# A change to a kernel

A Trainium2 kernel in Tile for eight cores. Each change is traced through the code before it is run; then its result is given, and at the end why.

## The inputs

From the reference program:

~~~python
D_MODEL = 2048
BATCH = 1
SEQ = 256
DEPTH = 2
CHUNK = 64
N_MIXERS = 2
N_HEADS = 16
HEAD_DIM = D_MODEL // N_HEADS
Q_BLOCK = 128
SGU_CHUNK = 128
SGU_WIDTH = D_MODEL
SGU_GROUPS = 16
SGU_GROUP_DIM = SGU_WIDTH // SGU_GROUPS
D_FF = 4 * D_MODEL
N_FOX = (DEPTH + 1) // 2
N_SGU = DEPTH // 2
EPS = 1e-6
NEG_INF = -1e30
kernel_name = "fox_gmlp_interleaved_hybrid"
_drawn_inputs = setup_float32
def setup_float32(seed: int = 0) -> dict:
    key = jax.random.key(0)
    ks = jax.random.split(key, 20)
    f32 = jnp.float32
    d_in = D_MODEL ** -0.5
    x = jax.random.normal(ks[0], (BATCH, SEQ, D_MODEL), f32)
    g_mix = 1.0 + 0.05 * jax.random.normal(ks[1], (DEPTH, D_MODEL), f32)
    g_mlp = 1.0 + 0.05 * jax.random.normal(ks[2], (DEPTH, D_MODEL), f32)
    fox_w_in = d_in * jax.random.normal(ks[3], (N_FOX, D_MODEL, 3 * D_MODEL + N_HEADS), f32)
    fox_b_f = jnp.linspace(2.0, 6.0, N_HEADS, dtype=f32)[None, :] + 0.1 * jax.random.normal(ks[4], (N_FOX, N_HEADS), f32)
    fox_g_q = 1.0 + 0.05 * jax.random.normal(ks[5], (N_FOX, HEAD_DIM), f32)
    fox_g_k = 1.0 + 0.05 * jax.random.normal(ks[6], (N_FOX, HEAD_DIM), f32)
    fox_w_out = d_in * jax.random.normal(ks[7], (N_FOX, D_MODEL, D_MODEL), f32)
    sgu_w_in = d_in * jax.random.normal(ks[8], (N_SGU, D_MODEL, 2 * SGU_WIDTH), f32)
    sgu_b_in = 0.02 * jax.random.normal(ks[9], (N_SGU, 2 * SGU_WIDTH), f32)
    sgu_g_v = 1.0 + 0.05 * jax.random.normal(ks[10], (N_SGU, SGU_GROUPS, SGU_GROUP_DIM), f32)
    sgu_w_s = 0.5 * SGU_CHUNK ** -0.5 * jax.random.normal(ks[11], (N_SGU, SGU_GROUPS, SGU_CHUNK, SGU_CHUNK), f32)
    sgu_b_s = 1.0 + 0.1 * jax.random.normal(ks[12], (N_SGU, SGU_GROUPS, SGU_CHUNK), f32)
    sgu_w_out = SGU_WIDTH ** -0.5 * jax.random.normal(ks[13], (N_SGU, SGU_WIDTH, D_MODEL), f32)
    mlp_w1 = d_in * jax.random.normal(ks[14], (DEPTH, D_MODEL, D_FF), f32)
    mlp_w2 = 0.5 * D_FF ** -0.5 * jax.random.normal(ks[15], (DEPTH, D_FF, D_MODEL), f32)
    return {"x": x, "g_mix": g_mix, "g_mlp": g_mlp,
            "fox_w_in": fox_w_in, "fox_b_f": fox_b_f, "fox_g_q": fox_g_q, "fox_g_k": fox_g_k, "fox_w_out": fox_w_out,
            "sgu_w_in": sgu_w_in, "sgu_b_in": sgu_b_in, "sgu_g_v": sgu_g_v, "sgu_w_s": sgu_w_s, "sgu_b_s": sgu_b_s, "sgu_w_out": sgu_w_out,
            "mlp_w1": mlp_w1, "mlp_w2": mlp_w2}
def setup_float32(seed=0):
    import zlib
    import numpy as np
    out = dict(_drawn_inputs(seed))
    spreads = {}
    factors = {'fox_g_q': 3.941, 'fox_g_k': 4.481, 'sgu_b_in': 5.017, 'sgu_g_v': 6.966}
    for name, (base, spread) in spreads.items():
        noise = np.random.default_rng([zlib.crc32(name.encode()), seed]).standard_normal(out[name].shape)
        drawn = base * np.exp(spread * noise) if base else spread * noise
        out[name] = __import__('jax').numpy.asarray(drawn.astype(out[name].dtype))
    for name, factor in factors.items():
        out[name] = (out[name] * factor).astype(out[name].dtype)
    return out
def setup_inputs():
    return {k: jnp.asarray(v).astype(jnp.bfloat16) for k, v in setup_float32(0).items()}
~~~

## The kernel

This version passes the check below.

~~~python
import concourse.bass as bass
from concourse import mybir
from concourse.masks import make_identity
BF = mybir.dt.bfloat16
F32 = mybir.dt.float32
AF = mybir.ActivationFunctionType
OP = mybir.AluOpType
AX = mybir.AxisListType
RG = [list(range(8))]
ALL = ("core_a", "core_b", "hbm")
P = 128
D = 2048
KT = 16
EPS = 1e-6
NEG = -1e30
DEPTH_DMA = 4
def input_shard_spec():
    return {
        "g_mlp": (None, ALL),
        "fox_b_f": (None, ALL),
        "fox_w_out": (None, None, ALL),
        "sgu_g_v": (None, ALL, None),
        "sgu_w_s": (None, ALL, None, None),
        "sgu_b_s": (None, ALL, None),
        "sgu_w_out": (None, None, ALL),
        "mlp_w1": (None, None, ALL),
    }
def kernel(tc, ins, outs):
    nc = tc.nc
    with (
        tc.sbuf_pool(name="cst", bufs=1) as cst,
        tc.sbuf_pool(name="wts", bufs=3) as wts,
        tc.sbuf_pool(name="wk", bufs=2) as wk,
        tc.psum_pool(name="acc", bufs=3) as accp,
        tc.psum_pool(name="wm", bufs=1) as wmp,
        tc.psum_pool(name="sm", bufs=4) as smp,
    ):
        def cb(shape, dt, name):
            return cst.tile(shape, dt, name=name)
        ORDER = ["o", "xg1", "a2a0", "xg2", "g", "xg3", "fin"]
        PIECES = [(0, 96), (96, 112), (208, 48)]
        NQ = len(PIECES)
        rbuf = [[cb([P, 8, 256], BF, f"r{i}_{c}") for i in range(3)] for c in range(2)]
        recv = {("fw", 0): cb([P, 8, 2 * KT], BF, "fw")[:]}
        for i, n in enumerate(ORDER):
            for c in range(2):
                t = rbuf[c][2 if n == "fin" else i % 3]
                recv[n, c] = t[:]
                if c == 1 and n == "fin":
                    del recv[n, c]
                    for q, (o, w) in enumerate(PIECES):
                        recv[f"fin{q}", c] = t[:].rearrange("p a b -> p (a b)")[:, 8 * o:8 * (o + w)].rearrange("p (s f) -> p s f", s=8)
                if n.startswith("xg"):
                    del recv[n, c]
                    th = t[:].rearrange("p a b -> p (a b)").rearrange("p (j s f) -> p j s f", j=2, s=8)
                    for j in range(2):
                        recv[f"{n}h{j}", c] = th[:, j]
                    recv["s" + n, c] = cb([P, 8, 2], BF, f"r_s{n}{c}")[:]
        axb = [cb([P, 8, 256], BF, f"ax{i}") for i in range(4)]
        for c in range(2):
            for t in range(4):
                tl = rbuf[c][1 - t][:] if t < 2 else axb[2 * c + t - 2][:]
                recv[f"ax{t}", c] = tl
        dmas = []
        DEP = mybir.DependencyInfo(mybir.DependencyClass.Sync, mybir.DependencyReason.DATA)
        def chain(i, small=False, depth=DEPTH_DMA):
            if len(dmas) >= depth:
                tc.add_manual_dep(i.ins, dmas[-depth].ins.name, DEP, reason="dma depth")
            if not small:
                dmas.append(i)
        x0 = ins["x"][0]
        rows0 = cb([KT, P], BF, "rows0")
        nc.scalar.dma_start(out=rows0[:], in_=ins["g_mix"][0].rearrange("(k p) -> k p", p=P))
        gqk_r = cb([1, 2, P], BF, "gqk_r")
        bf_b = cb([P, 2], BF, "bf_b")
        fwm = cb([P, 2, KT], BF, "fwm")
        xt = []
        for c in range(2):
            xt.append(wk.tile([P, D], BF, name=f"x{c}", tag="b4", bufs=4))
        def load_x(c):
            for h in range(2):
                chain(nc.sync.dma_start(out=xt[c][:, h * 1024:(h + 1) * 1024], in_=x0[c * P:(c + 1) * P, h * 1024:(h + 1) * 1024]))
        load_x(0)
        load_x(1)
        pid = nc.sync.partition_id()
        def group():
            t = wts.tile([P, 4, 4096], BF, name="w", tag="w")
            return t
        pending = []
        PUMP = {
            ("o", 0): 3, ("xg1", 0): 13, ("xg1", 1): 17, ("a2a0", 0): 3, ("xg2", 0): 1, ("sxg2", 0): 13, ("g", 0): 8, ("xg3", 0): 3,
            ("a2a0", 1): 7, ("xg2", 1): 2, ("sxg2", 1): 13, ("g", 1): 4, ("xg3", 1): 1000,
        }
        def release(key, gate):
            pump(PUMP.get(key, 0), gate)
        def pump(n, gate=None):
            for _ in range(min(n, len(pending))):
                i = pending.pop(0)()
                if gate is not None:
                    tc.add_manual_dep(i.ins, gate.ins.name, DEP, reason="dma gate")
                gate = None
        def load_w(t, i, src, nsplit=4, extra=()):
            k, n = src.shape[1], src.shape[2]
            tv = t[:, i, :].rearrange("p (k n) -> p k n", k=k)
            st = k // nsplit
            def piece(j):
                d = nc.sync.dma_start(out=tv[:, j * st:(j + 1) * st, :], in_=src[:, j * st:(j + 1) * st, :])
                chain(d, depth=nsplit - 1 if nsplit > 4 else 4)
                if j < len(extra):
                    chain(nc.sync.dma_start(out=extra[j][0], in_=extra[j][1]), True)
                return d
            for j in range(nsplit):
                pending.append(lambda j=j: piece(j))
            return tv
        wqv = ins["fox_w_in"][0].rearrange("(k p) n -> p k n", p=P)
        g0 = group()
        NR = 8
        rows = cb([NR, P], BF, "rows")
        xs = cb([P, 2, 256], BF, "xs")
        extra = [
            [
                (fwm[:], ins["fox_w_in"][0, bass.ds(pid * 256, 256), 6144:6160].rearrange("(k p) n -> p k n", p=P)),
                (gqk_r[:, 0, :], ins["fox_g_q"][0].unsqueeze(0)),
                (gqk_r[:, 1, :], ins["fox_g_k"][0].unsqueeze(0)),
                (bf_b[:], ins["fox_b_f"][0].partition_broadcast(P)),
            ],
            [
                (rows[0:2, :], ins["g_mlp"][0].rearrange("(k p) -> k p", p=P)),
                (rows[2:4, :], ins["g_mix"][1, bass.ds(pid * 256, 256)].rearrange("(k p) -> k p", p=P)),
                (rows[4:6, :], ins["g_mlp"][1].rearrange("(k p) -> k p", p=P)),
            ],
            [(rows[6:8, :], ins["sgu_b_s"][0])],
        ]
        w_qkv = [load_w(g0, i, wqv[:, :, bass.ds(pid * 256 + 2048 * i, 256)], extra=extra[i], nsplit=4) for i in range(3)]
        pump(12)
        ident = cb([P, P], BF, "ident")
        make_identity(nc, ident[:])
        ones1 = cb([P, 1], BF, "ones1")
        nc.vector.memset(ones1[:], 1.0)
        tl = cb([P, 1], F32, "tl")
        nc.scalar.activation(tl[:], ones1[:], AF.Ln)
        euler = cb([P, 4], F32, "euler")
        nc.vector.memset(euler[:], 2.718281828459045)
        mhalf = cb([P, 4], F32, "mhalf")
        nc.vector.memset(mhalf[:], -0.5)
        ones = cb([P, P], BF, "ones")
        nc.vector.memset(ones[:], 1.0)
        ucum = cb([P, P], BF, "ucum")
        nc.gpsimd.affine_select(out=ucum[:], in_=ones[:], pattern=[[1, P]], compare_op=OP.is_ge, fill=0.0, base=0, channel_multiplier=-1)
        zer = cb([P, P], BF, "zer")
        nc.vector.memset(zer[:], 0.0)
        pidg = nc.gpsimd.partition_id()
        pidv = nc.vector.partition_id()
        mask = cb([P, P], BF, "mask")
        nc.gpsimd.affine_select(out=mask[:], in_=zer[:], pattern=[[-1, P]], compare_op=OP.is_ge, fill=NEG, base=0, channel_multiplier=1)
        rD = float(D) ** 0.5
        rH = float(P) ** 0.5
        wg_ps = wmp.tile([P, 3, P], F32, name="warm")
        warm_ps, gqk_ps = wg_ps[:, 0, :], wg_ps[:, 1:3, :]
        gt0 = cb([P, KT], F32, "gt0")
        gt = cb([P, NR], F32, "gt")
        gqk = cb([P, 2, P], F32, "gqk")
        def warm(n):
            for _ in range(n):
                nc.tensor.matmul(warm_ps, lhsT=ones[:], rhs=ones[:], start=True, stop=True)
        def setup_g0():
            t = smp.tile([P, KT], BF, name="sm_g0", tag="sm")
            nc.tensor.transpose(t[:], rows0[:], ident[0:KT, 0:KT])
            nc.vector.tensor_scalar(gt0[:], t[:], rD, None, OP.mult)
        def setup_gqk():
            nc.tensor.matmul(gqk_ps, lhsT=ones[0:1, :], rhs=gqk_r[:], start=True, stop=True)
            return gqk_ps
        def setup_gqk2(t):
            nc.vector.tensor_scalar(gqk[:, 0, :], t[:, 0, :], rH * float(P) ** -0.5, None, OP.mult)
            nc.vector.tensor_scalar(gqk[:, 1, :], t[:, 1, :], rH, None, OP.mult)
        def setup_gt():
            t = smp.tile([P, NR], BF, name="sm_gt", tag="sm")
            nc.tensor.transpose(t[:], rows[:], ident[0:NR, 0:NR])
            nc.vector.tensor_scalar(gt[:, 0:6], t[:, 0:6], rD, None, OP.mult)
            nc.vector.tensor_copy(gt[:, 6:8], t[:, 6:8])
        w_fo = load_w(g0, 3, ins["fox_w_out"][0].rearrange("(k p) n -> p k n", p=P), nsplit=4)
        gv_b = cb([P, 2, P], BF, "gv_b")
        bin_b = cb([P, 2, 256], BF, "bin_b")
        ws = cb([P, 2, P], BF, "ws")
        sgu_consts = [
            (gv_b[:], ins["sgu_g_v"][0].partition_broadcast(P)),
            (bin_b[:], ins["sgu_b_in"][0].rearrange("(s n) -> s n", s=2)[:, bass.ds(pid * 256, 256)].partition_broadcast(P)),
            (ws[:], ins["sgu_w_s"][0].rearrange("g t s -> t g s")),
        ]
        def load_mlp(l):
            v1 = ins["mlp_w1"][l].rearrange("(k p) n -> p k n", p=P)
            ga = group()
            a = [load_w(ga, t, v1[:, :, t * 256:(t + 1) * 256], nsplit=4 + 4 * l) for t in range(4)]
            gb = group()
            if l == 0:
                v2 = ins["mlp_w2"][0, bass.ds(pid * 1024, 1024)].rearrange("(k p) n -> p k n", p=P)
                return a, [load_w(gb, t, v2[:, :, t * 512:(t + 1) * 512]) for t in range(4)], gb
            v2 = ins["mlp_w2"][1].rearrange("(s t j p) n -> p s t j n", s=8, t=4, j=2)[:, :, :, :, bass.ds(pid * 256, 256)]
            for t in range(4):
                for c in range(8):
                    def piece(t=t, c=c):
                        d = nc.sync.dma_start(out=gb[:, t, c * 512:(c + 1) * 512].rearrange("p (j n) -> p j n", j=2), in_=v2[:, c, t])
                        chain(d, depth=7)
                        return d
                    pending.append(piece)
            return a, gb[:].rearrange("p t (s j n) -> p t s j n", s=8, j=2)
        gvb = cb([P, 2, P], F32, "gvb")
        wsT = cb([P, 2, P], BF, "wsT")
        def setup_sgu():
            nc.vector.tensor_scalar(gvb[:], gv_b[:], rH, None, OP.mult)
            wsT_ps = smp.tile([P, 2, P], BF, name="sm_ws", tag="sm")
            for g in range(2):
                nc.tensor.transpose(wsT_ps[:, g, :], ws[:, g, :], ident[:])
            nc.vector.tensor_copy(wsT[:], wsT_ps[:])
            for g in range(2):
                nc.gpsimd.affine_select(out=wsT[:, g, :], in_=wsT[:, g, :], pattern=[[1, P]], compare_op=OP.is_ge, fill=0.0, base=0, channel_multiplier=-1)
        w_mlp = [load_mlp(0), None]
        siv = ins["sgu_w_in"][0].rearrange("(k p) n -> p k n", p=P)
        gs = group()
        w_si = [None, None]
        for i, sl in enumerate((1, 0)):
            w_si[sl] = load_w(gs, i, siv[:, :, bass.ds(pid * 256 + 2048 * sl, 256)], extra=sgu_consts if i == 0 else ())
        w_so = load_w(gs, 2, ins["sgu_w_out"][0].rearrange("(k p) n -> p k n", p=P))
        w_mlp[1] = load_mlp(1)
        pump(6)
        all_recv = [t[:] for r in rbuf + [axb] for t in r] + [t for k, t in recv.items() if k[0][0] == "s" or k[0] == "fw"]
        kT = cb([P, 2, 256], BF, "kT")
        v_all = cb([P, 2, 256], BF, "v_all")
        sp_all = cb([P, 2, 2, 2], BF, "sp_all")
        res = [None, None]
        with tc.collective(replica_groups=RG, shared_outs=all_recv, sems=len(recv)) as cc:
            sem = {k: cc.sems[i] for i, k in enumerate(recv)}
            def exchange(key, src):
                dst = recv[key]
                if key[0].startswith("a2a"):
                    n = cc.remote_dma_broadcast_einops(dst, src, remote_sem=sem[key], rearrange="R p S f -> S p R f")
                else:
                    n = cc.remote_dma_broadcast_einops(dst, src, remote_sem=sem[key], repeat="R p f -> S p R f")
                cc.wait_inc(sem[key], n, acquire=[dst])
                return dst
            def copy_xs(c):
                nc.gpsimd.tensor_copy(xs[:, c, :], xt[c][:, bass.ds(pidg * 256, 256)])
            def gain_res(c, x, gcol):
                rg = wk.tile([P, 2, P], F32, name=f"rg{c}", bufs=1)
                for j in range(2):
                    nc.scalar.activation(rg[:, j, :], x[:, j, :], AF.Copy, scale=gt[:, gcol + j:gcol + j + 1])
                R["rg", c] = rg
            def stage_res(c):
                t = smp.tile([P, 2, P], BF, name="sm_xr", tag="sm")
                for j in range(2):
                    nc.tensor.transpose(t[:, j, :], xs[:, c, j * P:(j + 1) * P], ident[:])
                xr = wk.tile([P, 2, P], BF, name=f"xr{c}", bufs=1)
                nc.scalar.copy(xr[:], t[:])
                R["xn", c] = xr
                gain_res(c, t, 0)
            def mean_sq(ss, name):
                e = wk.tile([P, 1], F32, name="e" + name)
                nc.vector.tensor_scalar(e[:], ss, D * EPS, None, OP.add)
                return e
            def rsqrt(x, name, n=1):
                r = wk.tile([P, n], F32, name=name)
                nc.gpsimd.tensor_tensor(r[:], x, mhalf[:, 0:n], OP.pow)
                return r
            bulk = []
            busy = []
            R = {}
            def add(g):
                bulk.append(g)
                return g
            def fill(us, w=0.0):
                if busy:
                    return
                busy.append(1)
                while us > 0 and bulk:
                    t = next(bulk[0], None)
                    if t is None:
                        bulk.pop(0)
                    else:
                        us -= t
                busy.pop()
                warm(int(min(us, w) / 0.066))
            def until(g):
                while g in bulk:
                    fill(0.001)
            def run(g):
                for _ in g:
                    pass
            def stage_xs(c):
                ss2 = wk.tile([P, 2], F32, name="ss2")
                junk = w_mlp[0][2][:, 3, 0:2048].rearrange("p (h n) -> p h n", h=2)
                R["ss2", c] = ss2
                for h in range(2):
                    xh = xt[c][:, h * 1024:(h + 1) * 1024]
                    nc.scalar.activation(junk[:, h, :], xh, AF.Square, accum_out=ss2[:, h:h + 1])
            def stage_e(c):
                e = wk.tile([P, 1], F32, name="e0")
                nc.vector.scalar_tensor_tensor(e[:], R["ss2", c][:, 0:1], D * EPS, R["ss2", c][:, 1:2], OP.add, OP.add)
                R["e", c] = e
                R["rs", c] = rsqrt(e[:], "rs0")
                pe = wk.tile([P, 1], F32, name="pe")
                nc.vector.tensor_scalar(pe[:], e[:], P * EPS, None, OP.mult)
                R["pe", c] = pe
            def stage_x(c, nw=0):
                xgT = wk.tile([P, KT, P], BF, name="xgT", tag="b4", bufs=4)
                R["x", c] = xgT
                for b in range(4):
                    t = smp.tile([P, 4, P], BF, name="sm_xt", tag="sm")
                    for j in range(4):
                        k = b * 4 + j
                        nc.tensor.transpose(t[:, j, :], xt[c][:, k * P:(k + 1) * P], ident[:])
                    nc.vector.tensor_tensor(xgT[:, b * 4:b * 4 + 4, :], t[:], gt0[:, b * 4:b * 4 + 4].unsqueeze(2).to_broadcast([P, 4, P]), OP.mult)
                    warm(nw)
                    yield 0.27
            def mm_x(o, xgT, w, t=0.131, nw=0):
                for k in range(KT):
                    nc.tensor.matmul(o, lhsT=xgT[:, k, :], rhs=w[:, k, :], start=(k == 0), stop=(k == KT - 1))
                    if k % 4 == 3:
                        warm(nw)
                    if k < KT - 1:
                        yield t
            z = wk.tile([P, 2, 2], F32, name="z")
            def stage_z(c):
                ps = smp.tile([P, KT], F32, name="sm_z", tag="sm")
                run(mm_x(ps[:], R["x", c], R["fw"]))
                nc.vector.scalar_tensor_tensor(z[:, c, :], ps[:, bass.ds(pidv * 2, 2)], R["rs", c][:], bf_b[:], OP.mult, OP.add)
            def stage_gate_a():
                az = wk.tile([P, 2, 2], F32, name="az")
                nc.vector.scalar_tensor_tensor(az[:], z[:], -1.0, z[:], OP.mult, OP.min)
                mz = wk.tile([P, 2, 2], F32, name="mz")
                nc.vector.tensor_scalar(mz[:], z[:], -1.0, 0.0, OP.mult, OP.max)
                ez = wk.tile([P, 4], F32, name="ez")
                nc.gpsimd.tensor_tensor(ez[:], euler[:], az[:].rearrange("p a b -> p (a b)"), OP.pow)
                R["g"] = (mz, ez)
            def stage_gate_b():
                mz, ez = R["g"]
                lz = wk.tile([P, 2, 2], F32, name="lz")
                nc.scalar.activation(lz[:].rearrange("p a b -> p (a b)"), ez[:], AF.Ln, bias=1.0)
                R["g"] = (mz, lz)
            def stage_sp():
                mz, az = R["g"]
                sp = wk.tile([P, 2, 2], F32, name="sp")
                nc.vector.tensor_tensor(sp[:], mz[:], az[:], OP.add)
                nc.vector.tensor_copy(sp_all[:, :, :, 0], sp[:])
                nc.vector.tensor_tensor(sp_all[:, :, :, 1], sp[:], sp_all[:, :, :, 0], OP.subtract)
            def dummy_exp():
                dm = wk.tile([P, 1], F32, name="dm")
                nc.scalar.activation(dm[:], R["g"][1][:, 0, 0:1], AF.Exp, scale=-1.0)
            def stage_bias(c):
                s = accp.tile([P, 2, 256], F32, name="acc_s", tag="acc")
                for h in range(2):
                    nc.tensor.matmul(s[:, h, c * P:(c + 1) * P], lhsT=ident[:], rhs=mask[:], start=(h == 0), stop=False, skip_group_check=True)
                    for cs in range(c + 1):
                        for part in range(2):
                            l = sp_all[:, cs, h, part:part + 1].to_broadcast([P, P])
                            nc.tensor.matmul(s[:, h, cs * P:(cs + 1) * P], lhsT=l, rhs=ucum[:], start=False, stop=False, skip_group_check=True)
                            if cs < c:
                                nc.tensor.matmul(s[:, h, c * P:(c + 1) * P], lhsT=l, rhs=ones[:], start=False, stop=False, skip_group_check=True)
                return s
            def stage_q(c, i, nw=0):
                ps = accp.tile([P, 2, P], F32, name="acc_qk", tag="acc")
                R["qkp", c, i] = ps
                yield from mm_x(ps[:], R["x", c], w_qkv[i], nw=nw)
                yield 0.131
            def chain_sq(c, i):
                ps = R["qkp", c, i]
                sq = wk.tile([P, 2, P], F32, name="sq")
                s2 = wk.tile([P, 2], F32, name="s2")
                for h in range(2):
                    nc.scalar.activation(sq[:, h, :], ps[:, h, :], AF.Square, accum_out=s2[:, h:h + 1])
                R["s2", c, i] = s2
            def chain_pow(c, i):
                t2 = wk.tile([P, 2], F32, name="t2")
                nc.vector.tensor_scalar(t2[:], R["s2", c, i][:], R["pe", c][:], None, OP.add)
                R["sc2", c, i] = rsqrt(t2[:], "sc2", 2)
                zg = wk.tile([P, 2, P], F32, name="zg")
                nc.vector.tensor_tensor(zg[:], R["qkp", c, i][:], gqk[:, i:i + 1, :].to_broadcast([P, 2, P]), OP.mult)
                R["zg", c, i] = zg
            def chain_mul(c, i):
                qk = wk.tile([P, 2, P], BF, name=f"qk{i}")
                nc.vector.tensor_tensor(qk[:], R["zg", c, i][:], R["sc2", c, i][:].unsqueeze(2).to_broadcast([P, 2, P]), OP.mult)
                R["qk", c, i] = qk
            def stage_qT(c, i):
                qk = R["qk", c, i]
                tp = smp.tile([P, 2, P], BF, name="sm_qkT", tag="sm")
                for h in range(2):
                    nc.tensor.transpose(tp[:, h, :], qk[:, h, :], ident[:])
                if i == 0:
                    qT = wk.tile([P, 2, P], BF, name="qT")
                    nc.vector.tensor_copy(qT[:], tp[:])
                    return qT
                nc.vector.tensor_copy(kT[:, :, c * P:(c + 1) * P], tp[:])
            def stage_v(c, nw=0):
                ps = accp.tile([P, 256], F32, name="acc_v", tag="acc")
                yield from mm_x(ps[:], R["x", c], w_qkv[2], nw=nw)
                nc.scalar.activation(v_all[:, c, :], ps[:], AF.Copy, scale=R["rs", c][:])
                yield 0.131
            def attn_scores(c, qT, s):
                nk = (c + 1) * P
                for h in range(2):
                    nc.tensor.matmul(s[:, h, 0:nk], lhsT=qT[:, h, :], rhs=kT[:, h, 0:nk], start=False, stop=(h == 1), skip_group_check=True)
                nm = wk.tile([P, 2], F32, name="nm")
                nc.vector.tensor_reduce(nm[:], s[:, :, 0:nk], AX.X, OP.max, negate=True)
                p = wk.tile([P, 2, 256], BF, name="p")
                l = wk.tile([P, 2], F32, name="l")
                for h in range(2):
                    nc.scalar.activation(p[:, h, 0:nk], s[:, h, 0:nk], AF.Exp, bias=nm[:, h:h + 1], accum_out=l[:, h:h + 1])
                R["p", c] = (p, l)
            def attn_norm(c):
                p, l = R["p", c]
                nk = (c + 1) * P
                rl = wk.tile([P, 2], F32, name="rl")
                nc.vector.reciprocal(rl[:], l[:])
                for h in range(2):
                    nc.vector.tensor_scalar(p[:, h, 0:nk], p[:, h, 0:nk], rl[:, h:h + 1], None, OP.mult)
                R["p", c] = p
            def attn_pT(c, dve=False):
                p = R["p", c]
                pt = smp.tile([P, 2, 2, P], BF, name="sm_pT", tag="sm")
                for h in range(2):
                    for b in range(c + 1):
                        nc.tensor.transpose(pt[:, h, b, :], p[:, h, b * P:(b + 1) * P], ident[:])
                pT = wk.tile([P, 2, 2, P], BF, name="pT")
                i = (nc.vector.tensor_copy if dve else nc.scalar.copy)(pT[:, :, 0:c + 1, :], pt[:, :, 0:c + 1, :])
                R["pT", c] = pT
                return i
            def attn_o(c):
                pT = R["pT", c]
                o = smp.tile([P, 2, P], F32, name="sm_o", tag="sm")
                for h in range(2):
                    for b in range(c + 1):
                        i = nc.tensor.matmul(o[:, h, :], lhsT=v_all[:, b, h * P:(h + 1) * P], rhs=pT[:, h, b, :], start=(b == 0), stop=(b == c))
                release(("o", c), i)
                oT = wk.tile([P, 256], BF, name="oT")
                nc.scalar.copy(oT[:], o[:].rearrange("p a b -> p (a b)"))
                r = exchange(("o", c), oT[:])
                if c == 1:
                    gl = wk.tile([P, 1], F32, name="gl")
                    nc.scalar.activation(gl[:], oT[:, 0:1], AF.Gelu_apprx_tanh)
                return r
            def post_half(c, j, ps, gcol, key, opened=False):
                pay = wk.tile([P, P], BF, name=f"pay{j}")
                g = gt[:, gcol + j:gcol + j + 1]
                if j == 0:
                    R["xo", c] = R["xn", c]
                    R["xn", c] = wk.tile([P, 2, P], F32, name=f"xn{c}")
                    R["sqx", c] = wk.tile([P, 2, P], BF, name="sqx")
                xn = R["xn", c][:, j, :]
                if opened:
                    nc.scalar.activation(pay[:], ps[:], AF.Copy, scale=g)
                else:
                    nc.vector.scalar_tensor_tensor(pay[:], ps[:], g, R["rg", c][:, j, :], OP.mult, OP.add)
                r = exchange((f"{key}h{j}", c), pay[:])
                if opened:
                    nc.scalar.copy(xn, ps[:])
                else:
                    nc.vector.tensor_tensor(xn, ps[:], R["xo", c][:, j, :], OP.add)
                nc.scalar.activation(R["sqx", c][:, j, :], ps[:] if opened else xn, AF.Square)
                return r
            def post(c, r, key, f):
                sqx = R["sqx", c]
                f()
                st = smp.tile([P, 1], F32, name="sm_st", tag="sm")
                for j in range(2):
                    nc.tensor.matmul(st[:], lhsT=sqx[:, j, :], rhs=ones1[:], start=(j == 0), stop=(j == 1))
                sth = wk.tile([P, 2], BF, name="sth")
                nc.vector.tensor_copy(sth[:, 0:1], st[:])
                i = nc.vector.tensor_tensor(sth[:, 1:2], st[:], sth[:, 0:1], OP.subtract)
                release(("s" + key, c), i)
                rst = exchange(("s" + key, c), sth[:])
                xn = R["xn", c]
                if key != "xg3":
                    gain_res(c, xn, {"xg1": 2, "xg2": 4}[key])
                if key == "xg3" or (key == "xg1" and c == 1):
                    hi = wk.tile([P, 2, P], BF, name=f"hi{c}", bufs=1)
                    lo = wk.tile([P, 2, P], BF, name=f"lo{c}", bufs=1)
                    nc.scalar.copy(hi[:], xn[:])
                    nc.vector.tensor_tensor(lo[:], xn[:], hi[:], OP.subtract)
                    res[c] = [hi, lo]
                R[key, c] = (r, rst)
            def gathered_ss(r, name):
                ss = wk.tile([P, 1], F32, name=name)
                nc.vector.tensor_reduce(ss[:], r, AX.XY, OP.add)
                return ss
            def xk(r, k):
                if type(r) is list:
                    return r[k % 2][:, k // 2, :]
                return r[:, k // 2, (k % 2) * P:(k % 2) * P + P]
            HALVES = [list(range(0, KT, 2)), list(range(1, KT, 2))]
            def stage_proj(c, r, w, gcol, key, f):
                rr = []
                for j in range(2):
                    ps = smp.tile([P, P], F32, name="sm_pr", tag="sm")
                    for k in range(KT):
                        i = nc.tensor.matmul(ps[:], lhsT=w[:, k, j * P:(j + 1) * P], rhs=xk(r, k), start=(k == 0), stop=(k == KT - 1))
                    rr.append(post_half(c, j, ps, gcol, key))
                release((key, c), i)
                post(c, rr, key, f)
            def send_ax(c, t):
                R["ax", c, t] = exchange((f"ax{t}", c), R["aq", c, t][:].rearrange("p a b -> p (a b)"))
            def mlp1(c, l, key, ts=range(4)):
                w1 = w_mlp[l][0]
                r = R[key, c][0]
                if l == 0 and 0 in ts:
                    R["a", c] = wk.tile([P, 8, P], BF, name="aT")
                for t in ts:
                    ps = accp.tile([P, 2, P], F32, name="acc_h", tag="acc")
                    if t == 0:
                        order = [(j, k) for hk in HALVES for j in range(2) for k in hk]
                    else:
                        order = [(j, k) for j in range(2) for k in range(KT)]
                    for n, (j, k) in enumerate(order):
                        nc.tensor.matmul(ps[:, j, :], lhsT=w1[t][:, k, j * P:(j + 1) * P], rhs=xk(r, k), start=(n == 0), stop=(n == 2 * KT - 1), skip_group_check=True)
                        if n < 2 * KT - 1:
                            yield 0.066
                    rl = wk.tile([P, 2, P], F32, name="relu")
                    nc.scalar.activation(rl[:], ps[:], AF.Relu)
                    if l == 0:
                        aq = R["a", c][:, 2 * t:2 * t + 2, :]
                        nc.vector.tensor_tensor(aq, rl[:], rl[:], OP.mult)
                    else:
                        aq = wk.tile([P, 2, P], BF, name="aq", bufs=4)
                        nc.vector.tensor_tensor(aq[:], rl[:], rl[:], OP.mult)
                        R["aq", c, t] = aq
                        if c == 1 and t == 3:
                            hold = wk.tile([P, 1], BF, name="hold")
                            nc.gpsimd.tensor_copy(hold[:], w_mlp[1][1][:, 3, 5, 0, 0:1])
                            for a in range(4):
                                send_ax(c, a)
                    yield 0.066
            def mlp2(c, l, key):
                w2 = w_mlp[l][1]
                aT = R["a", c]
                part = wk.tile([P, 8, 256], BF, name="part", tag="b4", bufs=4)
                rsq = wk.tile([P, 1], F32, name="rsq")
                for t in range(4):
                    for u in range(2 if t == 3 else 1):
                        n = 256 if t == 3 else 512
                        ps = accp.tile([P, n], F32, name="acc_y", tag="acc")
                        for h in range(8):
                            i = nc.tensor.matmul(ps[:], lhsT=aT[:, h, :], rhs=w2[t][:, h, u * n:(u + 1) * n], start=(h == 0), stop=(h == 7))
                            if u == 1 and h == 7:
                                release(("a2a%d" % l, c), i)
                            if h < 7:
                                yield 0.263 * n / 512
                        if t == 0:
                            ss = gathered_ss(R[key, c][1], "ssm")
                            e = mean_sq(ss[:], "em")
                            nc.vector.reciprocal(rsq[:], e[:])
                        o = part[:, 2 * t + u:2 * t + u + n // 256, :].rearrange("p a b -> p (a b)")
                        if t < 3 or u == 1:
                            nc.scalar.activation(o, ps[:], AF.Copy, scale=rsq[:])
                        else:
                            nc.vector.tensor_scalar(o, ps[:], rsq[:], None, OP.mult)
                        if u == 1:
                            R["p", c] = exchange(("a2a%d" % l, c), part[:])
                        yield 0.263 * n / 512
            def stage_resT(c):
                ps = smp.tile([P, 256], F32, name="sm_f", tag="sm")
                for j in range(2):
                    for n, part in enumerate(res[c]):
                        nc.tensor.matmul(ps[:, j * P:(j + 1) * P], lhsT=part[:, j, :], rhs=ident[:], start=(j == 0 and n == 0), stop=(j == 1 and n == 1), skip_group_check=True)
                rT = wk.tile([P, 256], F32, name="rT", tag="zg")
                nc.scalar.copy(rT[:], ps[:])
                R["rT", c] = rT
            def stage_rsq(c):
                rsq = wk.tile([P, 1], F32, name="rsq")
                ss = gathered_ss(R["xg3", c][1], "ssm")
                e = mean_sq(ss[:], "em")
                nc.vector.reciprocal(rsq[:], e[:])
                R["rsq", c] = rsq
            def mlp2_cols(c, o, w, key):
                w2 = w_mlp[1][1]
                ps = accp.tile([P, w], F32, name="acc_y", tag="acc")
                for t in range(4):
                    for r in range(8):
                        for j in range(2):
                            last = (t, r, j) == (3, 7, 1)
                            nc.tensor.matmul(ps[:], lhsT=R["ax", c, t][:, r, j * P:(j + 1) * P], rhs=w2[:, t, r, j, o:o + w], start=(t == r == j == 0), stop=last)
                            if not last:
                                yield 0.131 * w / 256
                of = wk.tile([P, w], BF, name=f"of{w}")
                nc.vector.scalar_tensor_tensor(of[:], ps[:], R["rsq", c][:], R["rT", c][:, o:o + w], OP.mult, OP.add)
                f = exchange((key, c), of[:])
                nc.sync.dma_start(out=outs[0][0, c * P:(c + 1) * P, :].rearrange("p (a b) -> p a b", a=8)[:, :, o:o + w], in_=f)
                yield 0.131 * w / 256
            def stage_red(c, gcol, key, f):
                r = R["p", c]
                rr = []
                if c == 1:
                    x = slice(P, 2 * P)
                    sm = wk.tile([P, P], F32, name="fsumh")
                    shi = wk.tile([P, P], BF, name="shi")
                    slo = wk.tile([P, P], BF, name="slo")
                    nc.vector.tensor_reduce(sm[:], r.rearrange("p s f -> p f s")[:, x, :], AX.X, OP.add)
                    nc.vector.tensor_copy(shi[:], sm[:])
                    nc.vector.tensor_tensor(slo[:], sm[:], shi[:], OP.subtract)
                for j in range(2):
                    x = slice(j * P, (j + 1) * P)
                    if j == c == 1:
                        fill(1.4)
                    ps = smp.tile([P, P], F32, name="sm_rd", tag="sm")
                    opened = j == 0 and c == 1
                    terms = [(shi[:], ident[:]), (slo[:], ident[:])] if j == c == 1 else [(r[:, q, x], ident[:]) for q in range(8)]
                    if opened:
                        terms = [(ident[:], p[:, j, :]) for p in res[c]] + terms
                    for n, (lh, rh) in enumerate(terms):
                        i = nc.tensor.matmul(ps[:], lhsT=lh, rhs=rh, start=(n == 0), stop=(n == len(terms) - 1))
                    rr.append(post_half(c, j, ps, gcol, key, opened))
                release((key, c), i)
                post(c, rr, key, f)
            def sgu_in(c):
                r, rst = R["xg2", c]
                ss = gathered_ss(rst, "sss")
                rs = rsqrt(mean_sq(ss[:], "es")[:], "rss")
                h = wk.tile([P, 2, 256], F32, name="h", bufs=1)
                uv = wk.tile([P, 2, 256], F32, name="uv", bufs=1)
                R["uv", c] = uv
                for i in (1, 0):
                    ps = accp.tile([P, 256], F32, name="acc_uv", tag="acc")
                    for n, k in enumerate(HALVES[0] + HALVES[1]):
                        nc.tensor.matmul(ps[:], lhsT=xk(r, k), rhs=w_si[i][:, k, :], start=(n == 0), stop=(n == KT - 1))
                        if n < KT - 1:
                            yield 0.131
                    nc.vector.scalar_tensor_tensor(h[:, i, :], ps[:], rs[:], bin_b[:, i, :], OP.mult, OP.add)
                    nc.scalar.activation(uv[:, i, :], h[:, i, :], AF.Gelu_apprx_tanh)
                    if i == 1:
                        sv = wk.tile([P, 2], F32, name="sv")
                        vs = wk.tile([P, 2, P], F32, name="vs", tag="sq")
                        for g in range(2):
                            vg = uv[:, 1, g * P:(g + 1) * P]
                            nc.vector.scalar_tensor_tensor(vs[:, g, :], vg, 1.0, vg, OP.mult, OP.mult, accum_out=sv[:, g:g + 1])
                        tv = wk.tile([P, 2], F32, name="tv")
                        nc.vector.tensor_scalar(tv[:], sv[:], P * EPS, None, OP.add)
                        rv = rsqrt(tv[:], "rv", 2)
                    else:
                        vn = wk.tile([P, 2, P], BF, name="vn")
                        R["vn", c] = vn
                        for g in range(2):
                            nc.vector.scalar_tensor_tensor(vn[:, g, :], uv[:, 1, g * P:(g + 1) * P], rv[:, g:g + 1], gvb[:, g, :], OP.mult, OP.mult)
                    yield 0.131
            def sgu_mix(c):
                vn, uv = R["vn", c], R["uv", c]
                mx = smp.tile([P, 2, P], F32, name="sm_mx", tag="sm")
                gated = wk.tile([P, 2, P], BF, name="gated")
                R["gated", c] = gated
                for g in range(2):
                    nc.tensor.matmul(mx[:, g, :], lhsT=wsT[:, g, :], rhs=vn[:, g, :], start=True, stop=True)
                for g in range(2):
                    nc.vector.scalar_tensor_tensor(gated[:, g, :], mx[:, g, :], gt[:, 6 + g:7 + g], uv[:, 0, g * P:(g + 1) * P], OP.add, OP.mult)
            def sgu_out(c):
                gated = R["gated", c]
                tp = smp.tile([P, 2, P], BF, name="sm_gT", tag="sm")
                for g in range(2):
                    i = nc.tensor.transpose(tp[:, g, :], gated[:, g, :], ident[:])
                release(("g", c), i)
                gT = wk.tile([P, 256], BF, name="gT")
                (nc.scalar.copy if c == 1 else nc.vector.tensor_copy)(gT[:], tp[:].rearrange("p a b -> p (a b)"))
                R["g", c] = exchange(("g", c), gT[:])
            def f(us, w=0.0):
                return lambda: fill(us, w)
            with tc.manual_schedule(engines={mybir.EngineType.PE, mybir.EngineType.Activation, mybir.EngineType.DVE, mybir.EngineType.Pool, mybir.EngineType.SP}):
                fwa = exchange(("fw", 0), fwm[:].rearrange("p a b -> p (a b)"))
                R["fw"] = fwa.rearrange("p r (a b) -> p (r a) b", b=KT)
                warm(22)
                stage_xs(0)
                stage_xs(1)
                setup_g0()
                run(stage_x(0))
                def step(g, n):
                    for _ in range(n):
                        next(g, None)
                qa = stage_q(0, 0)
                xb = stage_x(1)
                stage_e(0)
                step(xb, 1)
                warm(6)
                step(qa, 4)
                step(xb, 1)
                warm(2)
                step(qa, 4)
                step(xb, 1)
                warm(2)
                step(qa, 4)
                stage_e(1)
                step(xb, 2)
                setup_gqk2(setup_gqk())
                step(qa, 5)
                chain_sq(0, 0)
                stage_z(0)
                chain_pow(0, 0)
                stage_z(1)
                stage_gate_a()
                chain_mul(0, 0)
                stage_gate_b()
                qb = stage_q(1, 0)
                ka = stage_q(0, 1)
                step(ka, 17)
                stage_sp()
                qTa = stage_qT(0, 0)
                chain_sq(0, 1)
                chain_pow(0, 1)
                dummy_exp()
                sa = stage_bias(0)
                add(qb)
                fill(1.2)
                chain_mul(0, 1)
                stage_qT(0, 1)
                va = stage_v(0)
                bulk.insert(0, va)
                fill(0.4)
                attn_scores(0, qTa, sa)
                until(va)
                attn_norm(0)
                copy_xs(0)
                copy_xs(1)
                attn_pT(0, True)
                fill(0.4)
                oa = attn_o(0)
                until(qb)
                chain_sq(1, 0)
                chain_pow(1, 0)
                chain_mul(1, 0)
                setup_gt()
                kb = add(stage_q(1, 1))
                stage_res(0)
                until(kb)
                chain_sq(1, 1)
                chain_pow(1, 1)
                vb = stage_v(1)
                def b_out():
                    chain_mul(1, 1)
                    qTb = stage_qT(1, 0)
                    sb = stage_bias(1)
                    stage_qT(1, 1)
                    add(vb)
                    fill(0.4)
                    attn_scores(1, qTb, sb)
                    attn_norm(1)
                    until(vb)
                    stage_res(1)
                stage_proj(0, oa, w_fo, 0, "xg1", b_out)
                ma = add(mlp1(0, 0, "xg1", (0, 1)))
                fill(1.0)
                attn_pT(1)
                fill(1.1)
                ob = attn_o(1)
                until(ma)
                run(mlp1(0, 0, "xg1", (2,)))
                add(mlp1(0, 0, "xg1", (3,)))
                stage_proj(1, ob, w_fo, 0, "xg1", f(1.0))
                add(mlp1(1, 0, "xg1", (0, 1)))
                while bulk:
                    until(bulk[0])
                m0a = mlp2(0, 0, "xg1")
                step(m0a, 30)
                m0b1 = mlp1(1, 0, "xg1", (2,))
                step(m0b1, 6)
                run(m0a)
                def middle(c, l, us):
                    fill(us[0])
                    if c == 0:
                        setup_sgu()
                    stage_red(c, 2, "xg2", f(us[1]))
                    if c == 1:
                        send_ax(0, 0)
                    fill(us[2])
                    run(sgu_in(c))
                    fill(us[3])
                    sgu_mix(c)
                    fill(us[4])
                    sgu_out(c)
                    if c == 1:
                        send_ax(0, 1)
                    fill(us[5])
                    stage_proj(c, R["g", c], w_so, 4, "xg3", f(us[6]))
                    fill(us[7])
                add(m0b1)
                add(mlp1(1, 0, "xg1", (3,)))
                m0b = add(mlp2(1, 0, "xg1"))
                middle(0, 0, (2.8, 1.0, 1.0, 1.4, 0.9, 2.8, 1.0, 1.0))
                until(m0b)
                add(mlp1(0, 1, "xg3"))
                m1a = add(mlp2_cols(0, 0, 256, "fin"))
                middle(1, 0, (2.9, 1.5, 0.4, 1.1, 0.8, 2.1, 1.0, 0.2))
                stage_rsq(0)
                stage_resT(0)
                send_ax(0, 2)
                send_ax(0, 3)
                run(mlp1(1, 1, "xg3"))
                stage_rsq(1)
                stage_resT(1)
                until(m1a)
                cols = [mlp2_cols(1, o, w, f"fin{q}") for q, (o, w) in enumerate(PIECES)]
                step(cols[0], 48)
                step(cols[1], 16)
                for g in cols:
                    run(g)
~~~

## The check

Each version is built for the chip and then run in the instruction-level simulator with its race detector on. The run must end, and the outputs must be finite and agree with the reference within bounds. A version can fail by a data race, a semaphore race, a deadlock, NaN or inf, wrong values, a read of memory that it has not written, or a refusal by the build. The simulator fills memory that was never written with NaN and refuses most reads of bytes that still belong to an earlier tile. Tile gives a tile its slot at its first write; tiles of one tag take their slots in the order in which the code first writes them, while other ready work may be reordered; a deadlock over slots is found when the kernel is built. The race detector takes semaphore waits and drains, with what follows from them, as order. Queue order serves between TensorE's matmuls and transposes, except in the row-tile case below; on another engine it does not order a compute instruction's write after an earlier compute instruction's read, whatever the distance. It also counts as data races, when nothing orders them, two engines on one PSUM bank and 32-partition quadrant, reads included; two matmuls from different row tiles of one tiling mode into one bank and quadrant; and two Pool instructions in which different Q7 cores both read or both write the same 16 partitions, the cores being counted from each operand's start partition. A wait on an engine's compute instruction covers its earlier compute instructions. Most reads of SBUF or PSUM bytes last written under another tensor's name are refused, padding included.

## Change 1, to the kernel above

~~~diff
--- before.py
+++ after.py
@@ -89,7 +89,7 @@
         pending = []
         PUMP = {
             ("o", 0): 3, ("xg1", 0): 13, ("xg1", 1): 17, ("a2a0", 0): 3, ("xg2", 0): 1, ("sxg2", 0): 13, ("g", 0): 8, ("xg3", 0): 3,
-            ("a2a0", 1): 7, ("xg2", 1): 2, ("sxg2", 1): 13, ("g", 1): 4, ("xg3", 1): 1000,
+            ("a2a0", 1): 7, ("xg2", 1): 2, ("sxg2", 1): 14, ("g", 1): 3, ("xg3", 1): 1000,
         }
         def release(key, gate):
             pump(PUMP.get(key, 0), gate)
@@ -524,7 +524,7 @@
                         if c == 1 and t == 3:
                             hold = wk.tile([P, 1], BF, name="hold")
                             nc.gpsimd.tensor_copy(hold[:], w_mlp[1][1][:, 3, 5, 0, 0:1])
-                            for a in range(4):
+                            for a in range(3):
                                 send_ax(c, a)
                     yield 0.066
             def mlp2(c, l, key):
@@ -790,8 +790,10 @@
                 stage_rsq(1)
                 stage_resT(1)
                 until(m1a)
+                send_ax(1, 3)
                 cols = [mlp2_cols(1, o, w, f"fin{q}") for q, (o, w) in enumerate(PIECES)]
-                step(cols[0], 48)
-                step(cols[1], 16)
+                for _ in range(3):
+                    step(cols[0], 16)
+                    step(cols[1], 16)
                 for g in cols:
                     run(g)
~~~

### Trace

1. Hunks in order.
- `PUMP`: `("sxg2", 1)` goes 13 to 14 and `("g", 1)` 4 to 3. This touches weight-piece DMAs on the SP queue and their gates.
- `mlp1`, l=1, c=1, t=3: the loop sends `ax0` to `ax2` only. It touches `aq`, `recv["ax0..3", 1]` and their semaphores.
- Tail: `send_ax(1, 3)` now follows `until(m1a)`. `cols[0]` and `cols[1]` step 16/16 three times instead of 48 then 16, touching two `acc_y` tiles.

2. Which piece moves? After `pump(12)`, `pending` holds `w_fo` 0-3, layer-0 `ga` 4-19, `gb` 20-35, `w_si` 36-43, `w_so` 44-47, layer-1 `ga` 48-79 (8 x 4) and `gb` 80-111. Pops run 6, then 3→9, 13→22, 17→39, 3→42. The next five entries (1, 13, 8, 3, 7) reach 74 in whatever order `m0b` finishes, and `("xg2", 1)` reaches 76. `sxg2` used to take 76-88 and now takes 76-89; `g` used to take 89-92 and now takes 90-92. Both end at 93, and the 1000 takes 93-111.

3. Could piece 89 overwrite a live tile or close a cycle over slots? It is t=1, c=1 of layer-1 `gb`, third tag slot, formerly layer-0 `gb`. That slot's first new write is piece 80, already in the same release before the change. The last readers, `mlp2(1, 0)`, are traced before `until(m0b)`, which precedes `middle(1, ...)`. Gates attach only to the first popped piece: 76, as before, and now 90 instead of 89. Each gate instruction is traced before its `release`. Piece 89 keeps `chain(d, depth=7)`, pointing at piece 82. Every new edge points backwards; no cycle forms.

4. Is `hold` still fed? It reads `w_mlp[1][1][:, 3, 5, 0, 0:1]`, piece 80+24+5=109, popped at `("xg3", 1)`. That pop lies inside `stage_proj` of `middle(1)`, ahead of `run(mlp1(1, 1, "xg3"))`. Yes, written first.

5. Does the late send find its source intact? `aq` has `bufs=4`: c=0 takes four slots, c=1 reuses them. The c=1 t=3 tile replaces c=0 t=3, whose `send_ax(0, 3)` precedes `run(mlp1(1, 1, ...))`. No ninth `aq` exists, so the bytes remain until the moved send.

6. Is the destination free on the peers? `recv["ax3", 1]` is `axb[2*1+3-2]` = `axb[3]`, used by no other key. It has its own semaphore, chosen by key, so no other increments can meet its wait.

7. Does the swap against `("fin", 0)` create a cross-core cycle? Apart from the layer-1 weights, `m1a` reads only `R["ax", 0, t]`, `rsq` and `rT` for c=0, all sent or computed before `mlp1(1, 1)`. Each core therefore sends `fin` without needing anyone's `ax3` for c=1. The printed lines do not show which engine carries `wait_inc`. Even a blocking wait on the issuing queue for all eight `fin` sends would be met, after which `ax3` goes out.

8. Do later remote writes still follow peer reads? `fin0..2` for c=1 land in `rbuf[1][2]`, which held `xg3` for c=1, read by `mlp1(1, 1)` on each peer. A sender reaches `exchange(key, of[:])` only after 64 matmuls, including t=3, hence after every peer's `ax3`. That payload derives from the peer's last `mlp1` PSUM tile, so the reads are over. For `("fin", 0)` in `rbuf[0][2]`, the same chain runs through c=0's four `ax` messages, untouched.

9. Run the tail by hand. Each `cols` generator has 4x8x2=64 matmuls and yields after each. Round 1 covers t=0 of both, round 2 t=1, round 3 t=2. `start` fires at (0,0,0) only; after 48 steps neither has reached t=3 or `stop`. `run` finishes `cols[0]`, then `cols[1]`, then opens `cols[2]`. The entry `send_ax(1, 3)` precedes all, so `R["ax", 1, 3]` exists when indexed.

10. Could the interleaved groups clear one another? The two `acc_y` tiles occupy separate `acc` slots, one bank each, with three available. The Trainium skill's PSUM page says `first_mm` clears bits only in the 2 KiB bank it writes, so the 96- and 16-column sums survive. The first-write order stays `cols[0]`, `cols[1]`, `cols[2]`; the third can take the slot of the finished `m1a` or `mlp1` tile, or a finished piece.

11. Forecast: no fault emerged. The riskiest access is the postponed `ax3` message competing with `fin`; it is closed by `axb[3]` having a single key and by `m1a` depending, weights apart, only on c=0 data. The version is expected to pass.

Verdict before the run: it passes the check (chance of passing: 88 in 100).

### Result

The version passed the check.

## Why change 1 passed

A near version failed with a data race:

~~~text
concourse.bass_interp.WorkerRaceCondition: Worker process crashed during simulation: 1 (exit code 1), 2 (exit code 1), 3 (exit code 1), 5 (exit code 1), 6 (exit code 1), 7 (exit code 1), 8 (exit code 1)
Worker 1 raised bass_rust.RaceCondition: Multi-core race on ax3_128: prior op issued by core 3, current op issued by core 3 (detected on core 0)
WRITE(ax3_128) without proper synchronization with prior op WRITE(ax3_128) that updates collective_36_88 to 6, but this WRITE only waited on collective_36_88 >= 0.
[cut]
~~~

From that version to this one:

~~~diff
--- before.py
+++ after.py
@@ -792,5 +792,4 @@
                 until(m1a)
                 send_ax(1, 3)
-                send_ax(1, 3)
                 cols = [mlp2_cols(1, o, w, f"fin{q}") for q, (o, w) in enumerate(PIECES)]
                 for _ in range(3):
~~~

The place that could most easily break is the late message into `recv["ax3", 1]`. That buffer is `axb[3]`, used by no other key, and its semaphore is chosen by key. `mlp1` for `c == 1`, `l == 1` now sends only `range(3)`, and the tail sends the fourth once, with `send_ax(1, 3)` after `until(m1a)`. Each core therefore pushes once into each peer's slice and adds 2 to each peer's count, 16 in all.

The near version differs only by a second `send_ax(1, 3)`. The same sender then writes the same slice twice. `cc.wait_inc` executes nothing by default and holds later accesses of the acquired buffer on its own core. It says nothing to the sender about the earlier push having landed on a peer. The message matches: prior and current op were both issued by core 3 and detected on core 0, both write `ax3_128`, and the current write waited only on `collective_36_88 >= 0`. That `ax3_128` is `axb[3]` is likely, from the name.

The deciding rule, from the code and the message: one unsynchronised push per slice of a buffer and sender. The interleaved `cols` stay sound because their `acc_y` sums occupy separate PSUM slots.

On a chip. No chip run of this version is shown, and a pass in the simulator leaves that open.

The trace in hindsight. The forecast was right. Steps 6 and 8 decided it: `axb[3]` has one key, and `fin0` to `fin2` go out only after the `ax` data of every peer has been read. Step 7 left open "which engine carries `wait_inc`"; by default none does, since it executes nothing, so its fallback about a blocking wait was unnecessary.

Step 6 closed its question by key alone and did not count sends per key. The count is one: `range(3)` covers 0 to 2 and the tail covers 3.

Rechecked: the last pieces popped by the two changed releases are 89 and 92 (totals 90 and 93), piece 109 for `hold`, eight `aq` tiles on four slots, 64 matmuls per column group. One detail is false: step 10 speaks of "96- and 16-column sums", but `PIECES` gives `cols[1]` a width of 112; 16 is its count of matmuls per round. The conclusion stands, since 112 fp32 columns also fit in one bank.

To carry over. When a remote send is moved out of a loop, count the sends per key and buffer: the loop must drop exactly what the new place adds, because a sender's second push under the same key is not ordered after its first by that key's `cc.wait_inc` on its own core.
